# A change to a kernel

A Trainium2 kernel in Tile for eight cores. Each change is traced through the code before it is run; then its result is given, and at the end why.

## The inputs

From the reference program:

~~~python
D_MODEL = 1024
BATCH = 1
SEQ = 256
DEPTH = 2
GRID_W = 64
CTX_LEN = 256
CONV_W = 256
CONV_K = 31
RET_HEADS = 6
RET_DK = 32
RET_DV = 64
RET_W = RET_HEADS * RET_DV
RET_CHUNK = 128
RET_GN_EPS = 1e-5
MLA_HEADS = 6
MLA_Q_RANK = 192
MLA_KV_RANK = 128
MLA_D_NOPE = 64
MLA_D_ROPE = 32
MLA_D_V = 64
MLA_W = MLA_HEADS * MLA_D_V
MLA_SCALE = (MLA_D_NOPE + MLA_D_ROPE) ** -0.5
Q_BLOCK = 128
MIX_W = CONV_W + RET_W + MLA_W
ROPE_DIM = 32
ROPE_PAIRS = ROPE_DIM // 4
ROPE_BASE = 10000.0
N_EXPERTS = 16
N_GROUPS = 4
EXPERTS_PER_GROUP = N_EXPERTS // N_GROUPS
TOP_K = 2
D_EXPERT = 256
EPS = 1e-6
IN_SIZES = (2 * CONV_W, RET_HEADS * RET_DK, RET_HEADS * RET_DK, RET_W, RET_W, RET_W,
            MLA_Q_RANK, MLA_KV_RANK, MLA_D_ROPE)
IN_COLS = 2 * CONV_W + 2 * RET_HEADS * RET_DK + 3 * RET_W + MLA_Q_RANK + MLA_KV_RANK + MLA_D_ROPE
kernel_name = "hymba_conv_retnet_mla_groupmoe_dit"
_drawn_inputs = setup_float32
def setup_float32(seed: int = 0) -> dict:
    key = jax.random.key(0)
    ks = jax.random.split(key, 24)
    f32 = jnp.float32
    def nrm(k, shape, scale):
        return jax.random.normal(k, shape, f32) * scale
    D = D_MODEL
    return {
        "x": nrm(ks[0], (BATCH, SEQ, D), 1.0),
        "c": nrm(ks[1], (BATCH, D), 1.0),
        "ctx": nrm(ks[2], (BATCH, CTX_LEN, D), 1.0),
        "c_ctx": nrm(ks[3], (D,), 1.0),
        "ada_w": nrm(ks[4], (DEPTH, D, 6 * D), 0.5 * D ** -0.5),
        "ada_b": nrm(ks[5], (DEPTH, 6 * D), 0.02),
        "norm1_w": 1.0 + nrm(ks[6], (DEPTH, D), 0.05),
        "norm2_w": 1.0 + nrm(ks[7], (DEPTH, D), 0.05),
        "w_in": nrm(ks[8], (DEPTH, D, IN_COLS), D ** -0.5),
        "conv_dw": nrm(ks[9], (DEPTH, CONV_K, CONV_W), CONV_K ** -0.5),
        "conv_b": nrm(ks[10], (DEPTH, CONV_W), 0.02),
        "conv_ln_w": 1.0 + nrm(ks[11], (DEPTH, CONV_W), 0.05),
        "conv_ln_b": nrm(ks[12], (DEPTH, CONV_W), 0.02),
        "mla_q_norm_w": 1.0 + nrm(ks[13], (DEPTH, MLA_Q_RANK), 0.05),
        "mla_w_uq": nrm(ks[14], (DEPTH, MLA_Q_RANK, MLA_HEADS * (MLA_D_NOPE + MLA_D_ROPE)), MLA_Q_RANK ** -0.5),
        "mla_kv_norm_w": 1.0 + nrm(ks[15], (DEPTH, MLA_KV_RANK), 0.05),
        "mla_w_ukv": nrm(ks[16], (DEPTH, MLA_KV_RANK, MLA_HEADS * (MLA_D_NOPE + MLA_D_V)), MLA_KV_RANK ** -0.5),
        "w_out": nrm(ks[17], (DEPTH, MIX_W, D), MIX_W ** -0.5),
        "router_w": nrm(ks[18], (D, N_EXPERTS), D ** -0.5),
        "router_bias": nrm(ks[19], (N_EXPERTS,), 0.01),
        "moe_w_gate": nrm(ks[20], (DEPTH, N_EXPERTS, D, D_EXPERT), D ** -0.5),
        "moe_w_up": nrm(ks[21], (DEPTH, N_EXPERTS, D, D_EXPERT), D ** -0.5),
        "moe_w_down": nrm(ks[22], (DEPTH, N_EXPERTS, D_EXPERT, D), D_EXPERT ** -0.5),
        "final_norm_w": 1.0 + nrm(ks[23], (D,), 0.05),
    }
def setup_float32(seed=0):
    import zlib
    import numpy as np
    out = dict(_drawn_inputs(seed))
    spreads = {}
    factors = {'conv_b': 8.0,
     'conv_ln_w': 2.747,
     'conv_ln_b': 5.76,
     'mla_q_norm_w': 8.0,
     'mla_kv_norm_w': 8.0}
    for name, (base, spread) in spreads.items():
        noise = np.random.default_rng([zlib.crc32(name.encode()), seed]).standard_normal(out[name].shape)
        drawn = base * np.exp(spread * noise) if base else spread * noise
        out[name] = __import__('jax').numpy.asarray(drawn.astype(out[name].dtype))
    for name, factor in factors.items():
        out[name] = (out[name] * factor).astype(out[name].dtype)
    return out
def setup_inputs():
    return {k: jnp.asarray(v).astype(jnp.bfloat16) for k, v in setup_float32(0).items()}
~~~

## The kernel

This version passes the check below. Parts that the changes do not touch are left out, as marked.

~~~python
import math
import numpy as np
import concourse.bass as bass
from concourse import mybir
AX = ("core_a", "core_b", "hbm")
BF = mybir.dt.bfloat16
F32 = mybir.dt.float32
HF = mybir.dt.float16
U16 = mybir.dt.uint16
ACT = mybir.ActivationFunctionType
ALU = mybir.AluOpType
X = mybir.AxisListType.X
GROUPS = [list(range(8))]
SCALE = (64 + 32) ** -0.5
PIECES = ((0, 4), (4, 6), (6, 8))
HALVES = ((0, 4), (4, 8))
def input_shard_spec():
    return {
        "x": (None, AX, None),
        "ctx": (None, AX, None),
        "c": (None, AX),
        "c_ctx": (AX,),
        "ada_w": (None, AX, None),
        "moe_w_gate": (None, AX, None, None),
        "moe_w_up": (None, AX, None, None),
        "moe_w_down": (None, AX, None, None),
    }
def _tables():
# ... lines 29 to 66 left out
    for pid in range(8):
        for e in range(2):
            sel[pid, 2 * pid + e, e, :] = 1.0
    return (
        masks.reshape(8, 128, 4 * 2 * 6 * 64).astype(np.float16),
        rope.reshape(8, 128, 128).astype(np.float32),
# ... lines 73 to 75 left out
def kernel(tc, ins, outs):
    nc = tc.nc
    V, S, T, G, SY = nc.vector, nc.scalar, nc.tensor, nc.gpsimd, nc.sync
# ... lines 79 to 83 left out
    def gate(dma, *after):
        for a in after:
            if a is not None:
                tc.add_manual_dep(
                    dma.ins, a.ins.name,
                    mybir.DependencyInfo(mybir.DependencyClass.Sync, mybir.DependencyReason.DATA),
                    reason="load order",
                )
        return dma
    chain = []
    def cdma(out, in_, *after):
        d = gate(SY.dma_start(out=out, in_=in_), *after)
        if len(chain) >= 3:
            gate(d, chain[-3])
        chain.append(d)
        return d
    from contextlib import ExitStack
    with ExitStack() as es:
        P1 = es.enter_context(tc.sbuf_pool(name="one", bufs=1))
        W = es.enter_context(tc.sbuf_pool(name="work", bufs=1))
        PA = es.enter_context(tc.psum_pool(name="pacc", bufs=6))
        PT = es.enter_context(tc.psum_pool(name="ptr", bufs=2))
        def acc(shape):
            return PA.tile(shape, F32, name="acc", tag="acc")
        def ptr(shape, dt=HF):
            return PT.tile(shape, dt, name="ptr", tag="ptr")
# ... lines 110 to 112 left out
        pz = P1.tile([128, 8], F32, name="pz")
        V.memset(pz[:], 0.0)
        V.tensor_copy(pz[:, 0:1], pz[:, bass.ds(pidv, 1)])
        ada = {}
# ... lines 117 to 119 left out
        def load_ada(l, *after, part=(0, 1, 2)):
            if l not in ada:
                ada[l] = W.tile([128, 6144], BF, name="ada", tag="ada")
            for i in part:
                sl = slice(2048 * i, 2048 * i + 2048)
                cdma(ada[l][:, sl], ins["ada_w"][l, :, sl], *after)
        WSPL = [(512, 1280), (2048, 2400), (0, 512), (1280, 2048)]
        def load_win(l, *after, part=WSPL):
            if l not in w_in:
                w_in[l] = W.tile([128, 8, 2400], BF, name="w_in", tag="w_in")
            v = ins["w_in"][l].rearrange("(k p) c -> p k c", p=128)
            for a, b, *kks in part:
                for kk in kks or (0, 4):
                    cdma(w_in[l][:, kk:kk + 4, a:b], v[:, kk:kk + 4, a:b], *after)
        def load_wout(l, *after):
            w_out[l] = W.tile([128, 8, 1024], BF, name="w_out", tag="w_out")
            v = ins["w_out"][l].rearrange("(k p) c -> p k c", p=128)
            for kk in range(0, 8, 4):
                cdma(w_out[l][:, kk:kk + 4, :], v[:, kk:kk + 4, :], *after)
        def load_moe(l, *after):
            wg[l] = W.tile([128, 2, 8, 256], BF, name="wg", tag="wg")
            wu[l] = W.tile([128, 2, 8, 256], BF, name="wu", tag="wu")
            wd[l] = W.tile([128, 4, 1024], BF, name="wd", tag="wd")
            for e in range(2):
                for t, n in ((wg[l], "moe_w_gate"), (wu[l], "moe_w_up")):
                    cdma(t[:, e], ins[n][l, e].rearrange("(k p) c -> p k c", p=128), *after)
            for e in range(2):
                cdma(wd[l][:, 2 * e:2 * e + 2, :], ins["moe_w_down"][l, e].rearrange("(k p) c -> p k c", p=128), *after)
        crow = P1.tile([2, 128], BF, name="crow")
        SY.dma_start(out=crow[0:1, :], in_=ins["c_ctx"][:].unsqueeze(0))
        SY.dma_start(out=crow[1:2, :], in_=ins["c"][:, :])
        cst = P1.tile([128, 5, 128], HF, name="cst")
        SY.dma_start(out=cst[:], in_=d_consts[:, :].rearrange("p (a b) -> p a b", a=5))
        eye, rotm, cenm = (cst[:, i, :] for i in range(3))
        load_ada(0, part=(0,))
        dwr = P1.tile([62, 256], BF, name="dwr")
        G.dma_start(out=dwr[:], in_=ins["conv_dw"][:, :, :].rearrange("l k c -> (l k) c"))
        xr = W.tile([64, 1024], BF, name="xr", tag="ors")
        S.dma_start(out=xr[0:32, :], in_=ins["ctx"][0])
        S.dma_start(out=xr[32:64, :], in_=ins["x"][0])
        cstb = P1.tile([128, 3, 128], BF, name="cstb")
# ... lines 161 to 163 left out
        cst32 = P1.tile([128, 3, 128], F32, name="cst32")
# ... lines 165 to 167 left out
        vr1 = P1.tile([104, 128], BF, name="vr1")
        G.dma_start(out=vr1[96:104, :], in_=ins["norm1_w"][0:1, :].rearrange("l (m c) -> (l m) c", c=128))
        G.dma_start(out=vr1[0:96, :], in_=ins["ada_b"][:, :].rearrange("l (m c) -> (l m) c", c=128))
        vr2 = P1.tile([58, 128], BF, name="vr2")
        V.memset(vr2[:], 0.0)
        def ld2(eng, r0, src):
            eng.dma_start(out=vr2[r0:r0 + src.shape[0], 0:src.shape[1]], in_=src)
        def rows(n):
            return ins[n][:, :].rearrange("l (m c) -> (l m) c", c=128)
        ld2(G, 0, rows("norm1_w"))
        ld2(G, 16, rows("norm2_w"))
# ... lines 179 to 182 left out
        def load_vec():
            ld2(SY, 32, ins["final_norm_w"][:].rearrange("(m c) -> m c", c=128))
            ld2(SY, 44, rows("conv_ln_w"))
            ld2(SY, 48, rows("conv_ln_b"))
            ld2(SY, 56, ins["mla_q_norm_w"][1:2, 0:128])
            ld2(SY, 57, ins["mla_q_norm_w"][1:2, 128:192])
        load_win(0, part=[(2048, 2400), (0, 512, 0)])
        rope = P1.tile([128, 2, 64], F32, name="rope")
        SY.dma_start(out=rope[:], in_=d_rope[bass.ds(pid, 1)].rearrange("a p (b c) -> (a p) b c", b=2))
        wuq, wukv = {}, {}
        def load_mla(l, *aft):
            wuq[l] = W.tile([128, 2, 6, 128], BF, name="wuq", tag="wuq")
            wukv[l] = W.tile([128, 768], BF, name="wukv", tag="wukv")
            vq = ins["mla_w_uq"][l].rearrange("k (h c) -> k h c", h=6)
            SY.dma_start(out=wuq[l][:, 0, :, 0:96], in_=vq[0:128])
            SY.dma_start(out=wuq[l][0:64, 1, :, 0:96], in_=vq[128:192])
            gate(G.memset(wuq[l][64:128, 1], 0.0), *aft)
            SY.dma_start(out=wukv[l][:], in_=ins["mla_w_ukv"][l])
        msk = P1.tile([128, 4, 2, 6, 64], HF, name="msk")
        sel = P1.tile([16, 2, 128], HF, name="sel")
        rwb = P1.tile([128, 8, 16], BF, name="rwb")
        rbrow = P1.tile([1, 16], BF, name="rbrow")
        def load_msk(*after):
            gate(SY.dma_start(out=msk[:], in_=d_masks[bass.ds(pid, 1)].rearrange("a p (k d h t) -> (a p) k d h t", k=4, d=2, h=6)), *after)
        eps6 = P1.tile([128, 1], F32, name="eps6")
        V.memset(eps6[:], 1e-6)
        eps5 = P1.tile([128, 1], F32, name="eps5")
        V.memset(eps5[:], 1e-5)
        def rstd(out, ssq, n, eps, np_=128):
            shape = list(out.shape)
            t = W.tile(shape, F32, name="rtmp", tag="rtmp%d" % int(np.prod(shape[1:])), bufs=1 if shape[-1] * (shape[1] if len(shape) > 2 else 1) > 64 else 2)
            S.activation(t[:], ssq, ACT.Ln, bias=eps[0:shape[0], :], scale=1.0 / n)
            return S.activation(out, t[:], ACT.Exp, scale=-0.5)
        xT = P1.tile([128, 8, 64], F32, name="xT")
        px = ptr([128, 8, 64], BF)
# ... lines 218 to 220 left out
        ce = P1.tile([2, 128], F32, name="ce")
# ... lines 222 to 225 left out
        cs = P1.tile([2, 2, 128], HF, name="cs")
# ... lines 227 to 231 left out
        cT = P1.tile([128, 4], HF, name="cT")
        V.tensor_copy(cT[:], pc[:].rearrange("p a b -> p (a b)"))
        wukT = {}
        def prep_mla(l, *aft, act=None):
            pk = ptr([64, 6, 128], BF)
            for h in range(6):
                gate(T.transpose(pk[:, h, :], wukv[l][:, h * 128:h * 128 + 64], eyeb), *aft)
            wukT[l] = W.tile([64, 6, 128], BF, name="wukT", tag="wukT")
            gate(S.copy(wukT[l][:], pk[:]), act)
        qb1 = P1.tile([128, 4, 64], HF, name="qb1")
        qb2 = P1.tile([64, 2, 64], HF, name="qb2")
        qrh = P1.tile([128, 2, 6, 32], HF, name="qrh")
        qrl = P1.tile([128, 2, 6, 32], HF, name="qrl")
        V.memset(qrh[0:64], 0.0)
        V.memset(qrl[0:64], 0.0)
        kx = P1.tile([128, 2, 64], HF, name="kx")
        qx = P1.tile([128, 2, 64], HF, name="qx")
        cq32 = P1.tile([128, 2, 64], F32, name="cq32")
# ... lines 250 to 253 left out
        def build_diag(l, eng, aft=None, lo=0, hi=62):
            if l not in diag:
                diag[l] = W.tile([128, 2, 31, 128], BF, name="diag", tag="diag")
            last, n = None, -1
            for ck in range(62):
                if l == 0:
                    e = (G, V, S, V, G, V, S, V, S)[ck % 9]
                else:
                    e = (V, S, G)[ck % 3]
                if e is not eng:
                    continue
                n += 1
                if not lo <= n < hi:
                    continue
                c, k = ck // 31, ck % 31
                wk = dwT[:, c, 31 * l + k:31 * l + k + 1]
                o = diag[l][:, c, k, :]
                last = gate(S.activation(o, eyeb, ACT.Copy, scale=wk) if e is S else e.tensor_scalar_mul(o, eyeb, wk), aft)
            return last
        mods = {}
        def mods_mm(l, m0, m1, *aft):
            n = m1 - m0
            pm = acc([128, n, 2, 2])
            for m in range(n):
                gate(T.matmul(pm[:, m].rearrange("p h s -> p (h s)"), lhsT=ada[l][:, 128 * (m0 + m):128 * (m0 + m) + 128], rhs=cT[:],
                              start=True, stop=True), *(aft if m == 0 else ()))
            ms = W.tile([128, 2 * n], F32, name="ms", tag="ms%d" % n)
            r = V.tensor_reduce(ms[:].rearrange("p (m s) -> p m s", s=2), pm[:].rearrange("p m h s -> p m s h"), axis=X, op=ALU.add)
            return ms, r
        def mods_ag(l, ms, m0, m1):
            n = m1 - m0
            mr = W.tile([128, 8, 2 * n], F32, name="mr", tag="ptS1" if n == 32 else "pr")
            with tc.collective(replica_groups=GROUPS, shared_outs=[mr[:]], sems=1) as cc:
                inc = cc.remote_dma_broadcast_einops(mr[:], ms[:], remote_sem=cc.sems[0], repeat="R p f -> S p R f")
                cc.wait_inc(cc.sems[0], inc, acquire=[mr[:]])
            return mr
        def mods_fin(l, mr, m0, m1, *aft):
            if l not in mods:
                mods[l] = P1.tile([128, 6, 8, 2], F32, name=f"mods{l}")
            md = mods[l]
            mf = md[:].rearrange("p a b c -> p (a b c)")[:, 2 * m0:2 * m1]
            gate(V.tensor_reduce(mf, mr[:].rearrange("p r f -> p f r"), axis=X, op=ALU.add), *aft)
            mf = mf.rearrange("p (a c) -> p a c", c=2)
            V.tensor_add(mf, mf, vec1[:, 48 * l + m0:48 * l + m1].unsqueeze(2).to_broadcast([128, m1 - m0, 2]))
            for sec, w in ((1, vec1[:, 96:104] if l == 0 else vec2[:, 8:16]), (4, vec2[:, 16 + 8 * l:24 + 8 * l])):
                if m0 <= 8 * sec < m1:
                    V.scalar_tensor_tensor(out=md[:, sec], in0=md[:, sec], scalar=1.0,
                                           in1=w.unsqueeze(2).to_broadcast([128, 8, 2]),
                                           op0=ALU.add, op1=ALU.mult)
        rs0_i = []
        lastss = []
        lastres = []
        lastsnd = []
        def warm(n, after):
            pw = acc([128, 512])
            for i in range(n):
                gate(T.matmul(pw[:], lhsT=eye, rhs=cst[:, 0:4, :], start=True, stop=True), after)
        def xstat(s0, hp=False, pcs=PIECES):
            nt = 64 - 32 * s0
            sq = W.tile([128, 8, nt], F32 if hp else BF, name="sq", tag="ors" if hp else "sq")
            for ks in ((slice(0, 8),) if hp else [slice(*x) for x in pcs]):
                S.activation(sq[:, ks], xT[:, ks, 32 * s0:64], ACT.Square)
            pss = acc([128, nt])
            if hp:
                sqs = W.tile([128, nt], F32, name="sqs", tag="csq")
                V.tensor_reduce(sqs[:], sq[:].rearrange("p k t -> p t k"), axis=X, op=ALU.add)
                T.matmul(pss[:], lhsT=ones32, rhs=sqs[:], start=True, stop=True)
            for k in range(0 if hp else 8):
                lastss[:] = [T.matmul(pss[:], lhsT=ones32 if hp else ones, rhs=sq[:, k, :], start=(k == 0), stop=(k == 7))]
            rs = W.tile([128, nt], F32, name="rs", tag="rs")
            rs0_i[:] = [rstd(rs[:], pss[:], 1024, eps6)]
            return rs
        def split(hi, lo, src):
            a = S.copy(hi, src)
            return V.tensor_sub(lo, src, hi), a
        hsplit = []
        def norm_mod(l, sa, sb, s0, want32, rs=None, hilo=False):
            ns = 2 - s0
            nt = 32 * ns
            xv = xT[:, :, 32 * s0:64]
            md = mods[l]
            def bc(sec):
                return md[:, sec, :, s0:2].rearrange("p k s -> p (k s)").unsqueeze(2).to_broadcast([128, 8 * ns, 32]) if ns == 2 \
                    else md[:, sec, :, 1:2].to_broadcast([128, 8, 32])
            def f3(t):
                return t[:].rearrange("p k (s t) -> p (k s) t", t=32)
            t1 = acc([128, 8, nt])
            t2 = acc([128, 8 * ns, 32])
            if rs is not None:
                V.tensor_mul(t1[:], xv, rs[:].unsqueeze(1).to_broadcast([128, 8, nt]))
                V.tensor_tensor(t2[:], f3(t1), bc(sa), op=ALU.mult)
            else:
                for ka, kb in HALVES if want32 else PIECES:
                    ks, k2s = slice(ka, kb), slice(ns * ka, ns * kb)
                    if ns == 2:
                        gate(V.tensor_tensor(f3(t1)[:, k2s], f3(xT)[:, k2s], bc(sa)[:, k2s], op=ALU.mult), lastres[0])
                    else:
                        gate(V.tensor_tensor(t1[:, ks], xv[:, ks], bc(sa)[:, ks], op=ALU.mult), lastres[0])
                rs = xstat(s0, pcs=HALVES if want32 else PIECES)
                if want32:
                    warm(13 if ns == 2 else 6, lastss[0])
            hT = W.tile([128, 8, nt], HF, name="hT", tag="hT")
            if hilo:
                hp32 = acc([128, 8, nt])
                V.tensor_tensor(hp32[:].rearrange("p k (s t) -> p (k s) t", t=32), t2[:], bc(sb), op=ALU.add)
                hL = W.tile([128, 8, nt], HF, name="hL", tag="sq")
                hsplit.extend(split(hT[:], hL[:], hp32[:]))
                return hT, hL
            h32 = None
            for hf, st in ((0, 0), (0, 1), (1, 0), (1, 1)) if want32 else ((0, 0), (1, 0), (0, 1), (1, 1)):
                ks, k2s = slice(4 * hf, 4 * hf + 4), slice(4 * ns * hf, 4 * ns * hf + 4 * ns)
                if st == 0:
                    V.tensor_mul(t2[:, k2s].rearrange("p (k s) t -> p k (s t)", k=4), t1[:, ks],
                                 rs[:].unsqueeze(1).to_broadcast([128, 4, nt]))
                else:
                    V.tensor_tensor(hT[:, ks].rearrange("p k (s t) -> p (k s) t", t=32), t2[:, k2s],
                                    bc(sb)[:, k2s] if ns == 2 else bc(sb)[:, ks], op=ALU.add)
            if want32:
                h32 = W.tile([128, 8, nt], F32, name="h32", tag="ors")
                V.tensor_tensor(h32[:].rearrange("p k (s t) -> p (k s) t", t=32), t2[:], bc(sb), op=ALU.add)
            return hT, h32
        def resid(l, sec, po, s0, ka=0, kb=8):
            ns = 2 - s0
            nt = 32 * ns
            md = mods[l]
            nk = kb - ka
            if ns == 2:
                g = md[:, sec, ka:kb].rearrange("p k s -> p (k s)").unsqueeze(2).to_broadcast([128, 2 * nk, 32])
            else:
# ... lines 383 to 386 left out
            lastres[:] = [V.tensor_tensor(xT[:, ka:kb, 32 * s0:64], t[:], xT[:, ka:kb, 32 * s0:64], op=ALU.add)]
        def sigm(out, src, aft=None):
            n = out.shape[0]
            gate(S.activation(out, src, ACT.Exp, scale=-1.0), aft)
            S.activation(out, out, ACT.Ln, bias=ones32[0:n, 0:1])
            S.activation(out, out, ACT.Exp, scale=-1.0)
        def mixer(l, s0, after_recv):
            ns = 2 - s0
            nq = 32 * ns
            hp = l == 0
            hT, hL = norm_mod(l, 1, 0, 0, False, rs=rs0 if hp else None, hilo=hp)
            wi = w_in[l]
            KT = F32 if hp else HF
            def proj(out, c0, n, ss=0, two=False, aft=None):
                srcs = (hT, hL) if two and hp else (hT,)
                for k in range(8):
                    for i, h_ in enumerate(srcs):
                        mm = T.matmul(out, lhsT=wi[:, k, c0:c0 + n], rhs=h_[:, k, 32 * ss:64],
                                 start=(k == 0 and i == 0), stop=(k == 7 and i == len(srcs) - 1))
                        if k == 0:
                            gate(mm, aft)
                return mm
            if hp:
                warm(11, rs0_i[0])
                build_diag(0, V, hsplit[0], 14, 62)
                build_diag(0, S, hsplit[1], 12, 62)
            else:
                warm(6, lastss[0])
            if hp:
                pass
# ... lines 417 to 419 left out
            recv = W.tile([128, 10, 704], HF, name="recv", tag="hall")
            V.memset(recv[:, 0, ou:npay], 0.0)
            V.memset(recv[:, 9, ou:npay], 0.0)
            pay = W.tile([128, 704], HF, name="pay", tag="pay")
# ... lines 424 to 431 left out
            csq = W.tile([128, 64], F32, name="csq", tag="csq")
            S.activation(csq[:], psC[:, 0, :], ACT.Square)
            if hp:
                krx = W.tile([128, 64], F32, name="krx", tag="krx")
# ... lines 436 to 458 left out
            k1 = W.tile([128, 2, 64], F32, name="k1", tag="q1")
            k2 = W.tile([128, 2, 64], F32, name="k2", tag="q2")
            V.tensor_mul(k1[:], kx[:], cosb)
            V.tensor_mul(k2[:], prot[:], sinb)
            crs = W.tile([128, 64], F32, name="crs", tag="crs")
            rstd(crs[:], pcs[:], 128, eps6)
            if hp:
                cms = W.tile([128, 64], F32, name="cms", tag="cms")
                V.tensor_scalar(out=cms[:], in0=pcs[:], scalar1=1.0 / 128, scalar2=1e-6, op0=ALU.mult, op1=ALU.add)
                cnw = W.tile([128, 64], F32, name="cnw", tag="cnw")
# ... lines 469 to 471 left out
            c32 = W.tile([128, 64], F32, name="c32", tag="c32") if hp else None
            V.scalar_tensor_tensor(out=c32[:] if hp else pay[:, 128:192], in0=psC[:, 0, :], scalar=vec2[:, 52 + l:53 + l],
                                   in1=crs[:], op0=ALU.mult, op1=ALU.mult)
            if hp:
                split(pay[:, 128:192], pay[:, 192:256], c32[:])
                kr2 = W.tile([128, 64], F32, name="kr2", tag="kr2")
# ... lines 478 to 487 left out
            mr2 = W.tile([128, 8, 64], F32, name="mr", tag="ptS1") if hp else None
            with tc.collective(replica_groups=GROUPS, shared_outs=[recv[:]] + ([mr2[:]] if hp else []), sems=3 if hp else 2) as cc:
# ... lines 490 to 499 left out
                ug = W.tile([128, 2, 64], F32, name="ug", tag="ug")
# ... lines 501 to 510 left out
                vx = W.tile([128, 3, 64], HF, name="vx", tag="vx")
# ... lines 512 to 514 left out
                lastpv = S.copy(payv, pcen[:])
                incs.append(cc.remote_dma_broadcast_einops(
                    recv[:, 1:9, oA:npay].bitcast(U16), pay[:, oA:npay].bitcast(U16),
                    remote_sem=cc.sems[1], repeat="R p f -> S p R f"))
# ... lines 519 to 525 left out
                if hp:
                    ms2, _ = mods_mm(0, 16, 48, lastpq)
                    incs.append(cc.remote_dma_broadcast_einops(mr2[:], ms2[:], remote_sem=cc.sems[2], repeat="R p f -> S p R f"))
                cc.wait_inc(cc.sems[0], incs[0], acquire=[recv[:, 1:9, 0:oA]])
                cc.wait_inc(cc.sems[1], incs[1], acquire=[recv[:, 1:9, oA:npay]])
                if hp:
                    cc.wait_inc(cc.sems[2], incs[2], acquire=[mr2[:]])
            if hp:
                load_win(0, payus[0], part=[WSPL[3]])
                load_msk(payus[0])
                gate(G.tensor_copy(wuq[l][:, 0, :, 96:128], wuq[l][:, 0, :, 64:96]), payus[0], lastpv)
# ... lines 537 to 543 left out
            q1 = W.tile([128, 2, nq], F32, name="q1", tag="q1")
            q2 = W.tile([128, 2, nq], F32, name="q2", tag="q2")
# ... lines 546 to 553 left out
            qsq = W.tile([128, 2, nq], F32, name="qsq", tag="qsq")
# ... lines 555 to 557 left out
            kv = W.tile([128, 7, 2, 256], HF, name="kv", tag="kv_snd")
            def unpack(dst, src, eng, *aft):
                src = src.rearrange("p r (s t) -> p s r t", s=2)
                dst = dst.rearrange("p s (r t) -> p s r t", r=8)
                f = S.copy if eng is S else eng.tensor_copy
                return gate(f(dst, src), *aft)
            un1 = unpack(kv[:, 1], rv[:, :, 64:128], G, lastsq)
            un0 = unpack(kv[:, 0], rv[:, :, 0:64], V, lastqb)
            after_recv(un1)
            pqs = acc([128, nq])
            T.matmul(pqs[:], lhsT=ones32, rhs=qsq[:, 0, :], start=True, stop=False)
            lastqs = T.matmul(pqs[:], lhsT=ones32[0:64, :], rhs=qsq[0:64, 1, :], start=False, stop=True)
            qrs = W.tile([128, nq], F32, name="qrs", tag="qrs")
            rstd(qrs[:], pqs[:], 192, eps6)
            cqn = W.tile([128, 2, nq], HF, name="cqn", tag="cqn")
# ... lines 573 to 581 left out
            if hp:
                cqL = W.tile([128, 2, nq], HF, name="cqL", tag="cqL")
# ... lines 584 to 587 left out
            if hp:
                u0 = W.tile([128, 3072], F32, name="u0", tag="ada")
                unpack(ckl, rv[:, :, 192:256], S, cqa)
            nu = 4 if hp else 2
            uw = W.tile([128, 4, 2, 3, 32], HF, name="uw", tag="uw")
# ... lines 593 to 598 left out
            psG = []
            def gate_proj(aft):
                psG.append(acc([128, 6, nq]))
                for i in range(6):
                    proj(psG[0][:, i, :], 1280 + 128 * i, 128, s0, aft=aft)
            if not hp:
                gate_proj(lastpq)
            pss_ = []
            for kt in range(4):
# ... lines 608 to 615 left out
                ss = W.tile([128, 6, n], HF, name="ss", tag="ss%d" % n, bufs=2 if n == 64 else 4)
                gate(S.copy(ss[:], ps[:]), cqa)
                pss_.append((ss, n, qs))
            mq = 128 if hp else 96
            pqu = acc([mq, 6, nq])
# ... lines 621 to 625 left out
            qn = W.tile([mq, 6, nq], HF, name="qn", tag="qn")
# ... lines 627 to 629 left out
            if hp:
                qnl = W.tile([mq, 6, nq], HF, name="qnl", tag="qnl")
# ... lines 632 to 634 left out
            uwf = uw[:].rearrange("p c s b t -> p c s (b t)")
            def conv_mm(lo, hi, aft):
                for ck in range(lo, hi):
                    c, k = ck // 31, ck % 31
                    for i in range(nu // 2):
                        m_ = T.matmul(pcv[:, c, :], lhsT=diag[l][:, c, k, :], rhs=uwf[:, c + 2 * i, s0:2, 17 + k:49 + k],
                                      start=(k == 0 and i == 0), stop=(k == 30 and i == nu // 2 - 1))
                        if ck == lo and i == 0:
                            gate(m_, aft)
                return m_
# ... lines 645 to 657 left out
            r1 = W.tile([128, 6, nq], F32, name="r1", tag="pp0")
            r2 = W.tile([128, 6, nq], F32, name="r2", tag="pp1")
            gate(V.tensor_mul(r1[64:mq], pqu[64:mq], cr6), uwc)
            gate(V.tensor_mul(r2[64:mq], pqr[64:mq], sr6), uwc)
            qa = W.tile([128, ns, 6, 32], HF, name="qa", tag="qa")
            qr = qrh if hp else W.tile([96, ns, 6, 32], HF, name="qr", tag="qr")
            if hp:
                qal = W.tile([128, ns, 6, 32], HF, name="qal", tag="qal")
# ... lines 666 to 679 left out
            mixT = W.tile([128, 8, nq], HF, name="mixT", tag="mixT")
            mixL = W.tile([128, 5, 64], HF, name="mixL", tag="mixL")
            lastc1 = conv_mm(20, 44, lastqa) if not hp else None
            tiles = []
            for s in reversed(range(s0, 2)):
                nk = 256 * (s + 1)
                for g in range(2):
                    ps = acc([96, nk])
                    hs = slice(3 * g, 3 * g + 3)
                    fl = lambda t: t.rearrange("p s k -> p (s k)")[:, 0:nk]
                    lq = lambda t: t[:, s - s0, hs, :].rearrange("p h t -> p (h t)")
                    if hp:
                        prods = [(lq(qa), fl(ckv)), (lq(qa), fl(ckl)), (lq(qal), fl(ckv)), (lq(qrh), fl(kv[:, 1])),
                                 (lq(qrl), fl(kv[:, 1]))]
                    else:
                        prods = [(lq(qa), fl(ckv)), (lq(qr[64:96]), fl(krv[64:96]))]
                    for i, (a_, b_) in enumerate(prods):
                        lastsc = gate(T.matmul(ps[:], lhsT=a_, rhs=b_, start=(i == 0), stop=(i == len(prods) - 1)), lastc1)
                    tiles.append((s, g, nk, ps))
            conv_mm(31 if hp else 44, 62, lastsc)
            probs = {}
            prt = W.tile([96, 1536], KT, name="prt", tag="pr")
            dgs = W.tile([96, 4, 96], KT, name="dgs", tag="dgs")
            pofs = 0
            for s, g, nk, ps in tiles:
                mx = W.tile([96, 1], F32, name="mx", tag="mx%d%d" % (s, g))
# ... lines 706 to 708 left out
                sm = W.tile([96, 1], F32, name="sm", tag="sm%d%d" % (s, g))
# ... lines 710 to 714 left out
            def mk_yb():
                yb = W.tile([128, 2, nq], F32, name="yb", tag="yb")
                for c in range(2):
                    lastyb = gate(S.activation(yb[:, c, :], pcv[:, c, :], ACT.Identity, bias=vec2[:, 40 + 2 * l + c:41 + 2 * l + c]), lastexp)
                return yb, lastyb
            ybt = None
            if not hp:
                ybt, lastyb = mk_yb()
            vtok = W.tile([128, 4, 4, 128], HF, name="vtok", tag="vt_he")
            for kt in range(4):
                s, half = kt // 2, kt % 2
                nj = 3 if hp else 4
                pt = PA.tile([128, nj, 128], HF, name="acc", tag="acc")
# ... lines 728 to 744 left out
            for kt, (ss, n, qs) in enumerate(pss_):
                pp = W.tile([128, 2, 6, n], HF, name="pp", tag="pp%d" % kt)
                for d in range(2):
                    gate((V, G)[d].tensor_mul(pp[:, d], ss[:], msk[:, kt, d, :, 32 * qs:64]),
                         lastqk if d == 0 else None)
                pr_.append((pp, qs))
            if hp:
                mods_fin(0, mr2, 16, 48, lastdg)
                late_prep(lastdg)
            def ret_part():
                pro = acc([128, 2, 3, nq])
                for d in range(2):
                    for h in range(6):
                        p0 = 64 * (h % 2)
                        for kt in range(4):
                            pp, qs = pr_[kt]
                            T.matmul(pro[p0:p0 + 64, d, h // 2, 32 * (qs - s0):nq],
                                     lhsT=vtok[:, kt].rearrange("p a b -> p (a b)")[:, 64 * h:64 * h + 64],
                                     rhs=pp[:, d, h, :], start=(kt == 0), stop=(kt == 3), skip_group_check=True)
                return pro
            def ret_tail(pro):
                sgt = W.tile([128, 6, nq], F32, name="sgt", tag="sgt")
                sigm(sgt[:], psG[0][:], lastact)
                sg = W.tile([128, 6, nq], HF, name="sgb", tag="sgb")
                gate(V.tensor_mul(sg[:], psG[0][:], sgt[:]), lastqk)
                osq = W.tile([128, 6, nq], BF, name="osq", tag="osq")
# ... lines 771 to 774 left out
                ors = W.tile([128, 6, nq], F32, name="ors", tag="ors")
                rstd(ors[:], pvv[:], 64, eps5)
                on = W.tile([128, 6, nq], HF, name="on", tag="on")
                og = W.tile([128, 6, nq], F32, name="og", tag="sgt")
# ... lines 779 to 781 left out
            def mla_part(mid=None):
                pav = acc([128, ns, 6, 32])
                for s in reversed(range(s0, 2)):
                    nkt = 2 * (s + 1)
# ... lines 786 to 788 left out
                    else:
                        ptS = W.tile([128, nkt, 192], HF, name="ptS", tag="ptS%d" % s)[:]
# ... lines 791 to 804 left out
                    for kt in range(nkt):
                        lp_ = T.matmul(pav[:, s - s0].rearrange("p h t -> p (h t)"), lhsT=ckt[:, kt, :], rhs=ptS[:, kt, :],
                                 start=(kt == 0), stop=(kt == nkt - 1), skip_group_check=True)
                return pav, lp_
            def mla_b(pav):
                av = W.tile([128, ns, 6, 32], KT, name="av", tag="qn")
# ... lines 811 to 822 left out
            def conv_tail():
# ... lines 824 to 827 left out
                yc = W.tile([128, 2, nq], F32, name="yc", tag="yc")
                mu = W.tile([128, nq], F32, name="mu", tag="mu")
# ... lines 830 to 834 left out
                ysq = W.tile([128, 2, nq], F32, name="ysq", tag="ysq")
                S.activation(ysq[:], yc[:], ACT.Square)
                return yc, ysq
            def conv_tail2(yc, ysq, aft):
                pyv = acc([128, nq])
                for c in range(2):
                    gate(T.matmul(pyv[:], lhsT=ones32, rhs=ysq[:, c, :], start=(c == 0), stop=(c == 1)), aft)
                yrs = W.tile([128, nq], F32, name="yrs", tag="yrs")
                rstd(yrs[:], pyv[:], 256, eps6)
                yz = W.tile([128, 2, nq], F32, name="yz", tag="yz")
# ... lines 845 to 849 left out
                ysg = W.tile([128, 2, nq], F32, name="ysg", tag="ysg")
# ... lines 851 to 864 left out
            else:
                yc, ysq = ycs
                sgt = W.tile([128, 6, nq], F32, name="sgt", tag="sgt")
                sigm(sgt[:], psG[0][:], lastact)
                sg = W.tile([128, 6, nq], HF, name="sgb", tag="sgb")
                gate(V.tensor_mul(sg[:], psG[0][:], sgt[:]), lastqk)
                osq = W.tile([128, 6, nq], BF, name="osq", tag="osq")
                yrs = W.tile([128, nq], F32, name="yrs", tag="yrs")
                ors = W.tile([128, 6, nq], F32, name="ors", tag="ors")
                mids = []
                def mid():
                    pro = ret_part()
                    prof = pro[:].rearrange("p d j q -> p (d j) q")
                    S.activation(osq[:], prof, ACT.Square)
                    pyv = acc([128, nq])
                    for c in range(2):
                        T.matmul(pyv[:], lhsT=ones32, rhs=ysq[:, c, :], start=(c == 0), stop=(c == 1))
                    rstd(yrs[:], pyv[:], 256, eps6)
                    pvv = acc([128, 6, nq])
                    T.matmul(pvv[:], lhsT=blkm, rhs=osq[:], start=True, stop=True)
                    rstd(ors[:], pvv[:], 64, eps5)
                    mids.append(prof)
                pav_, lastpav = mla_part(mid)
                prof = mids[0]
                av = W.tile([128, ns, 6, 32], KT, name="av", tag="qn")
# ... lines 890 to 895 left out
                og = W.tile([128, 6, nq], F32, name="og", tag="sgt")
                V.tensor_mul(og[:], prof, sg[:])
                yz = W.tile([128, 2, nq], F32, name="yz", tag="yz")
# ... lines 899 to 903 left out
                ysg = W.tile([128, 2, nq], F32, name="ysg", tag="ysg")
                sigm(ysg[:], yz[:])
                V.tensor_copy(mixT[:, 5:8, :], pml[:])
                on = W.tile([128, 6, nq], HF, name="on", tag="on")
# ... lines 908 to 911 left out
            def wout_terms(terms, last, ms=range(8)):
                for m in ms:
                    for i, (k, r_, first) in enumerate(terms):
                        T.matmul(po[m // 4][:, m % 4, :], lhsT=w_out[l][:, k, 128 * m:128 * m + 128], rhs=r_, start=(first and m % 4 == 0),
                                 stop=(last and i == len(terms) - 1), skip_group_check=True)
            if hp:
                wout_terms([(k, mixT[:, k, :], k == 0) for k in (0, 1)] +
                           ([(k, mixL[:, i, :], False) for i, k in ((0, 0), (1, 1))] if hp else []), False)
                wout_terms([(k, mixT[:, k, :], False) for k in (5, 6, 7)] +
                           ([(k, mixL[:, i, :], False) for i, k in ((2, 5), (3, 6), (4, 7))] if hp else []), False)
                for hf in range(2):
                    wout_terms([(k, mixT[:, k, :], False) for k in (2, 3, 4)], True, range(4 * hf, 4 * hf + 4))
                    resid(l, 2, po[hf], s0, 4 * hf, 4 * hf + 4)
            else:
                wout_terms([(k, mixT[:, k, :], k == 5) for k in (5, 6, 7)], False)
                wout_terms([(k, mixT[:, k, :], False) for k in (2, 3, 4)], False)
                for hf in range(2):
                    wout_terms([(k, mixT[:, k, :], False) for k in (0, 1)], True, range(4 * hf, 4 * hf + 4))
                    resid(l, 2, po[hf], s0, 4 * hf, 4 * hf + 4)
        hook3 = []
        def moe(l, s0, hook1=None):
            ns = 2 - s0
            nq = 32 * ns
            N = 8 * nq
            h2, h32 = norm_mod(l, 4, 3, s0, True)
            hall = W.tile([128, 8, 8, nq], HF, name="hall", tag="hall")
            with tc.collective(replica_groups=GROUPS, shared_outs=[hall[:]], sems=2) as cc:
                incs = []
                for hf in range(2):
                    ks = slice(4 * hf, 4 * hf + 4)
                    incs.append(cc.remote_dma_broadcast_einops(
                        hall[:, :, ks].rearrange("p r k t -> p r (k t)"), h2[:, ks].rearrange("p k t -> p (k t)"),
                        remote_sem=cc.sems[hf], repeat="R p f -> S p R f"))
                for hf in range(2):
                    cc.wait_inc(cc.sems[hf], incs[hf], acquire=[hall[:, :, 4 * hf:4 * hf + 4]])
            plg = acc([nq, 16])
            for k in range(8):
                lastr = T.matmul(plg[:], lhsT=h32[:, k, :], rhs=late["rw32"][:, k, :], start=(k == 0), stop=(k == 7))
            def sm(shape, name):
                return W.tile(shape, F32, name=name, tag=name)
            af = sm([nq, 16], "af")
            sigm(af[:], plg[:])
            sl = sm([nq, 4, 2, 2], "sl")
            slf = sl[:].rearrange("p a b c -> p (a b c)")
            V.tensor_add(slf, af[:], late["rb"][0:nq, :])
            mx2, sm2 = sm([nq, 4, 2], "mx2"), sm([nq, 4, 2], "sm2")
            V.tensor_max(mx2[:], sl[:, :, :, 0], sl[:, :, :, 1])
            V.tensor_add(sm2[:], sl[:, :, :, 0], sl[:, :, :, 1])
            gs, gs2 = sm([nq, 4], "gs"), sm([nq, 4], "gs2")
# ... lines 961 to 975 left out
            gt = W.tile([nq, 16], HF, name="gt", tag="gt")
            V.tensor_scalar_mul(gt[:], wt[:], ws[:])
            gbc = W.tile([128, 2, N], HF, name="gbc", tag="ptS1")
            def gates_tr(mm):
                pgt = ptr([16, nq])
                gate(T.transpose(pgt[:], gt[:], eye[0:nq, 0:nq]), mm)
                gT = W.tile([16, nq], HF, name="gT", tag="gT")
                V.tensor_copy(gT[:], pgt[:])
                gall = W.tile([16, 8, nq], HF, name="gall", tag="gall")
                with tc.collective(replica_groups=GROUPS, shared_outs=[gall[:]], sems=1) as cc:
                    inc = cc.remote_dma_broadcast_einops(gall[:], gT[:], remote_sem=cc.sems[0], repeat="R p f -> S p R f")
                    cc.wait_inc(cc.sems[0], inc, acquire=[gall[:]])
                return gall
            def gates_bc(gall):
                for e in range(2):
                    pg = acc([128, N])
                    T.matmul(pg[:], lhsT=sel[:, e, :], rhs=gall[:].rearrange("p r t -> p (r t)"), start=True, stop=True)
                    V.tensor_copy(gbc[:, e, :], pg[:])
            warm(2 if l == 0 else 3, lastr)
            he = W.tile([128, 4, N], HF, name="he", tag="vt_he")
            blocks = []
            def finish(e, f, pg, pu):
                sl_ = W.tile([128, N], HF, name="sil", tag="pp%d" % f)
                ls = S.activation(sl_[:], pg[:], ACT.Silu)
                ug_ = W.tile([128, N], HF, name="ugt", tag="pp%d" % (2 + f))
                V.tensor_mul(ug_[:], pu[:], gbc[:, e, :])
                return V.tensor_mul(he[:, 2 * e + f, :], ug_[:], sl_[:]), ls
            for e in range(2):
                for f in range(2):
# ... lines 1005 to 1013 left out
                    if e == 0 and f == 0:
                        firstmm = mm
                        if l == 0:
                            gall = gates_tr(mm)
                        blocks.append((e, f, pg, pu))
                    elif (l == 0 and e == 0) or (l == 1 and e == 1 and f == 0):
                        gates_bc(gall)
# ... lines 1021 to 1023 left out
                    elif e == 0:
                        blocks.append((e, f, pg, pu))
                    else:
                        _, lastsil = finish(e, f, pg, pu)
# ... lines 1028 to 1030 left out
            snd = W.tile([128, 64 * nq], HF, name="snd", tag="kv_snd")
            arc = W.tile([128, 64 * nq], HF, name="arc", tag="hall")
            def piece(t, ka, kb):
                return t[:, 8 * ka * nq:8 * kb * nq].rearrange("p (r f) -> p r f", r=8)
            def down(ka, kb):
                sv = piece(snd, ka, kb).rearrange("p r (k t) -> p r k t", t=nq)
                for m in range(ka, kb):
# ... lines 1038 to 1046 left out
                    else:
                        S.copy(sv[:, :, m - ka, :], pd[:])
                return mm
            with tc.collective(replica_groups=GROUPS, shared_outs=[arc[:]], sems=len(PIECES)) as cc:
                incs = []
                for i, (ka, kb) in enumerate(PIECES):
                    lastd = down(ka, kb)
                    incs.append(cc.remote_dma_broadcast_einops(piece(arc, ka, kb), piece(snd, ka, kb),
                                                               remote_sem=cc.sems[i], rearrange="R p S f -> S p R f"))
                for i, (ka, kb) in enumerate(PIECES):
                    cc.wait_inc(cc.sems[i], incs[i], acquire=[piece(arc, ka, kb)])
            if l == 0:
                prep_mla(1, lastd, act=lastsnd[0])
                hook3[0](lastsnd[0])
            for i, (ka, kb) in enumerate(PIECES):
                psm = acc([128, kb - ka, nq])
# ... lines 1063 to 1066 left out
                if i < 2:
                    warm(2, lp_)
        ms0, msr = mods_mm(0, 0, 16)
        mr0 = mods_ag(0, ms0, 0, 16)
        load_win(0, msr, part=[(512, 1280)])
        load_vec()
        load_win(0, msr, part=[(0, 512, 4)])
        load_mla(0)
        load_ada(0, part=(1, 2))
        SY.dma_start(out=sel[:], in_=d_sel[bass.ds(pid, 1)].rearrange("a p (e c) -> (a p) e c", e=2))
        SY.dma_start(out=rwb[:], in_=ins["router_w"][:, :].rearrange("(k p) e -> p k e", p=128))
        SY.dma_start(out=rbrow[:], in_=ins["router_bias"][:].unsqueeze(0))
        rs0 = xstat(0, hp=True)
        vec1 = P1.tile([128, 104], F32, name="vec1")
        vec2 = P1.tile([128, 58], F32, name="vec2")
# ... lines 1082 to 1084 left out
        dwT = P1.tile([128, 2, 62], F32, name="dwT")
# ... lines 1086 to 1091 left out
        build_diag(0, G)
        mods_fin(0, mr0, 0, 16, dg)
        late = {}
        def late_prep(lp):
            rw32 = P1.tile([128, 8, 16], F32, name="rw32")
            gate(V.tensor_copy(rw32[:], rwb[:]), lp)
            prb = acc([64, 16])
            gate(T.matmul(prb[:], lhsT=ones[0:1, 0:64], rhs=rbrow[:], start=True, stop=True), lp)
            rb = P1.tile([64, 16], F32, name="rb")
            V.tensor_copy(rb[:], prb[:])
            wuv32 = P1.tile([128, 6, 64], F32, name="wuv32")
            gate(V.tensor_copy(wuv32[:], wukv[0][:].rearrange("p (h c) -> p h c", c=128)[:, :, 64:128]), lp)
            late["rw32"], late["rb"], late["wuv32"] = rw32, rb, wuv32
        def post0(a):
            load_wout(0, a)
            load_moe(0, a)
            load_win(1, a, part=WSPL[:2])
        mixer(0, 0, post0)
        def moe0(a, a2, lastsil_):
            load_ada(1, a)
            load_win(1, a, part=WSPL[2:])
            load_mla(1, a)
            build_diag(1, V, a2)
            build_diag(1, S, lastsil_)
            build_diag(1, G, a2)
            ms1, _ = mods_mm(1, 0, 48)
            mr1 = mods_ag(1, ms1, 0, 48)
            hook3.append(lambda a_: mods_fin(1, mr1, 0, 48, a_))
        moe(0, 0, moe0)
        mixer(1, 1, lambda a: (load_wout(1, a), load_moe(1, a)))
        moe(1, 1)
        xv = xT[:, :, 32:64]
        sq = W.tile([128, 8, 32], BF, name="sqf", tag="sq")
        t1 = W.tile([128, 8, 32], BF, name="yf", tag="yf")
        for ka, kb in PIECES:
            S.activation(sq[:, ka:kb], xv[:, ka:kb], ACT.Square)
            gate(V.tensor_mul(t1[:, ka:kb], xv[:, ka:kb], vec2[:, 32:40][:, ka:kb].unsqueeze(2).to_broadcast([128, kb - ka, 32])), lastres[0])
        pss = acc([32, 1])
        for k in range(8):
            lp_ = T.matmul(pss[:], lhsT=sq[:, k, :], rhs=ones[:, 0:1], start=(k == 0), stop=(k == 7))
        pys = []
        for hf in range(2):
            py = ptr([32, 4, 128], BF)
            for k in range(4):
                gate(T.transpose(py[:, k, :], t1[:, 4 * hf + k, :], eyeb), lp_ if hf else None)
            pys.append(py)
        rs = W.tile([32, 1], F32, name="rsf", tag="rsf")
        rstd(rs[:], pss[:], 1024, eps6)
        yo = W.tile([32, 2, 512], BF, name="yo", tag="ors")
        ya = W.tile([32, 2, 8, 512], BF, name="ya", tag="w_out")
        with tc.collective(replica_groups=GROUPS, shared_outs=[ya[:]], sems=2) as cc:
            incs = []
            for hf in range(2):
# ... lines 1145 to 1147 left out
                else:
                    S.activation(yo[:, hf, :], src, ACT.Copy, scale=rs[:])
                incs.append(cc.remote_dma_broadcast_einops(ya[:, hf], yo[:, hf], remote_sem=cc.sems[hf],
                                                           repeat="R p f -> S p R f"))
            for hf in range(2):
# ... lines 1153 to 1157 left out
~~~

## The check

Each version is built for the chip and then run in the instruction-level simulator with its race detector on. The run must end, and the outputs must be finite and agree with the reference within bounds. A version can fail by a data race, a semaphore race, a deadlock, NaN or inf, wrong values, a read of memory that it has not written, or a refusal by the build. The simulator fills memory that was never written with NaN and refuses most reads of bytes that still belong to an earlier tile. Tile gives a tile its slot at its first write; tiles of one tag take their slots in the order in which the code first writes them, while other ready work may be reordered; a deadlock over slots is found when the kernel is built.

## Change 1, to the kernel above

~~~diff
--- before.py
+++ after.py
@@ -271,12 +271,14 @@
                 last = gate(S.activation(o, eyeb, ACT.Copy, scale=wk) if e is S else e.tensor_scalar_mul(o, eyeb, wk), aft)
             return last
         mods = {}
-        def mods_mm(l, m0, m1, *aft):
+        def mods_mm(l, m0, m1, *aft, red=True):
             n = m1 - m0
             pm = acc([128, n, 2, 2])
             for m in range(n):
                 gate(T.matmul(pm[:, m].rearrange("p h s -> p (h s)"), lhsT=ada[l][:, 128 * (m0 + m):128 * (m0 + m) + 128], rhs=cT[:],
                               start=True, stop=True), *(aft if m == 0 else ()))
+            return mods_red(pm, n) if red else pm
+        def mods_red(pm, n, *aft):
             ms = W.tile([128, 2 * n], F32, name="ms", tag="ms%d" % n)
             r = V.tensor_reduce(ms[:].rearrange("p (m s) -> p m s", s=2), pm[:].rearrange("p m h s -> p m s h"), axis=X, op=ALU.add)
             return ms, r
@@ -301,6 +303,8 @@
                                            in1=w.unsqueeze(2).to_broadcast([128, 8, 2]),
                                            op0=ALU.add, op1=ALU.mult)
         rs0_i = []
+        pms1 = []
+        mr1s = []
         lastss = []
         lastres = []
         lastsnd = []
@@ -351,7 +355,9 @@
                         gate(V.tensor_tensor(t1[:, ks], xv[:, ks], bc(sa)[:, ks], op=ALU.mult), lastres[0])
                 rs = xstat(s0, pcs=HALVES if want32 else PIECES)
                 if want32:
-                    warm(13 if ns == 2 else 6, lastss[0])
+                    warm(9 if ns == 2 else 6, lastss[0])
+                    if ns == 2:
+                        pms1[:] = [mods_mm(1, 0, 48, lastss[0], red=False)]
             hT = W.tile([128, 8, nt], HF, name="hT", tag="hT")
             if hilo:
                 hp32 = acc([128, 8, nt])
@@ -945,6 +951,9 @@
                 for hf in range(2):
                     cc.wait_inc(cc.sems[hf], incs[hf], acquire=[hall[:, :, 4 * hf:4 * hf + 4]])
             plg = acc([nq, 16])
+            if l == 0:
+                ms1, _ = mods_red(pms1[0], 48)
+                mr1s[:] = [mods_ag(1, ms1, 0, 48)]
             for k in range(8):
                 lastr = T.matmul(plg[:], lhsT=h32[:, k, :], rhs=late["rw32"][:, k, :], start=(k == 0), stop=(k == 7))
             def sm(shape, name):
@@ -1105,18 +1114,15 @@
         def post0(a):
             load_wout(0, a)
             load_moe(0, a)
-            load_win(1, a, part=WSPL[:2])
         mixer(0, 0, post0)
+        load_ada(1)
         def moe0(a, a2, lastsil_):
-            load_ada(1, a)
-            load_win(1, a, part=WSPL[2:])
+            load_win(1, a)
             load_mla(1, a)
             build_diag(1, V, a2)
             build_diag(1, S, lastsil_)
             build_diag(1, G, a2)
-            ms1, _ = mods_mm(1, 0, 48)
-            mr1 = mods_ag(1, ms1, 0, 48)
-            hook3.append(lambda a_: mods_fin(1, mr1, 0, 48, a_))
+            hook3.append(lambda a_: mods_fin(1, mr1s[0], 0, 48, a_))
         moe(0, 0, moe0)
         mixer(1, 1, lambda a: (load_wout(1, a), load_moe(1, a)))
         moe(1, 1)
~~~

### Trace

1. The diff by hunk.
 - `mods_mm` gains `red=True`; its reduction moves to `mods_red(pm, n, *aft)`. This touches PSUM tag `acc` and SBUF tag `ms%d`.
 - Two lists, `pms1` and `mr1s`, are added.
 - In `norm_mod`, for `want32` and `ns == 2`, `warm` drops from 13 to 9 matmuls, and 48 matmuls on `ada[1]` go into a new `acc` tile.
 - In `moe`, for `l == 0`, the reduction and `mods_ag(1, ms1, 0, 48)` (tag `pr`, one semaphore) come before the router matmuls.
 - `post0` loses `load_win(1, a, part=WSPL[:2])`.
 - `load_ada(1)` moves to between `mixer(0, 0, post0)` and `moe`.
 - The hook `moe0` now calls `load_win(1, a)` whole and drops its own matmuls and gather. `hook3` reads `mr1s[0]`.

2. `mods_mm` and `mods_red`. The calls `mods_mm(0, 0, 16)` and `mods_mm(0, 16, 48, lastpq)` leave `red` at True, so each returns `(ms, r)` from `mods_red(pm, n)` with n = 16 and 32. Both callers unpack a pair. With `red=False` the PSUM tile itself comes back. `mods_red` is defined before any call runs. `aft` in `mods_red` is never used and no caller passes it. The reduce has one PSUM input and writes fp32 SBUF, so it is legal on the Vector engine.

3. How often does the new branch in `norm_mod` run? The mixer passes `want32` False. `moe(0, 0)` passes True with `s0 = 0`, so `ns = 2`; `moe(1, 1)` has `ns = 1`. In `moe(0, 0)`, `rs` is None, so the branch with `warm` is reached. It runs once, and `pms1[0]` is set before `moe` reads it under `l == 0`.

4. Is `ada[1]` a name with written bytes by then? `load_ada(1)` runs before `moe(0, 0, moe0)` and makes the tile, then three DMAs cover columns 0 to 2048, 2048 to 4096 and 4096 to 6144. The matmuls read `128 * m` to `128 * m + 128` for m = 0, 24 and 47: 0 to 128, 3072 to 3200, 6016 to 6144. All lie inside. Tile tracks the read after the DMA write, so the first matmul waits for the first part. `cT` lives in `P1` from the start.

5. The slot of tag `ada`, one buffer of 12288 bytes. First writes in code order are `ada[0]`, `u0` (3072 fp32, also 12288 bytes), `ada[1]`. `u0` is created in the mixer of layer 0. Some of its writers are in left-out lines, but every line of `mixer(0, 0, ...)` is emitted before `load_ada(1)`. The first DMA into `ada[1]` therefore waits for the release of `u0`. No later tile takes the tag in the printed code, since `u0` is under `hp`.

6. Can that waiting DMA hold the SY queue in a cycle? `cdma` gates a transfer on `chain[-3]`. Before `load_ada(1)` the chain ends with the loads of `w_out[0]`, `wg[0]`, `wu[0]`, `wd[0]`, all gated on `un1`. None of these depends on the mixture of experts. The release of `u0` depends on mixer compute, whose SY loads were issued earlier. Behind the `ada[1]` DMAs come the `load_win(1, a)` and `load_mla(1, a)` transfers, first needed by layer 1 or by `prep_mla(1, ...)` later in `moe`. The dependencies run forward only.

7. Whether `w_in` is still complete. `WSPL` gives 512–1280, 2048–2400, 0–512 and 1280–2048, each with kk = 0 and 4. Together that is columns 0 to 2400 of eight k blocks. The default `part=WSPL` is used, so the earlier two removed pieces are included. `if l not in w_in` creates the tile on this first call. Its slot waits for the last reader of `w_in[0]`, and those are all in mixer 0. The gate `a` is handed in by a left-out line of `moe`; the same parameter gated the other pieces before.

8. PSUM tag `acc`, six slots. First writes in `norm_mod` of `moe(0, 0)` go `t1`, `pss`, `pw`, `pm`, `t2`; `t2` is named early but first written after `rs`. `pm` is 48 × 4 fp32 = 768 bytes, inside one 2 KiB bank. Next comes `plg`, first written after the reduction in code. Is there a cycle? The first matmul into `pm` needs `lastss[0]`, the `ada[1]` part and a free slot. At that point `t1`, `pss`, `pw` and `pm` need four slots, and the mixer's `po` pair is finished by `resid`, on whose last add `t1` is gated. `t2` takes a fifth and does not feed `pm`. `plg` makes six even with nothing freed; `pss` is free after its `Ln` anyway. `pm` is freed by one Vector reduction ahead of the expert `pg`/`pu` tiles, so the expert phase carries one tile fewer than with the old hook.

9. Do the 48 matmuls clear each other's sums? Each is `start=True, stop=True` on its own four columns. The Trainium skill's PSUM page says `first_mm` clears has_written bits over the bank and quadrants, not the data. No column is accumulated twice, so the 48 results survive. `pm` has its own bank, which keeps `warm`, `t1` and `t2` apart from it. The reduction reads `pm` after the matmuls through Tile's tracked dependency, so no Vector read meets a TensorE write in that bank.

10. Gather tile, tag `pr`, one buffer. Printed uses run `mr0`, `prt` of mixer 0, `mr1`, `prt` of mixer 1. `mr1` is 8 × 96 × 4 = 3072 bytes against 1536 × 4 = 6144 for `prt`. The order of first writes has not changed. `prt` of mixer 0 has all its readers before `moe`, and `mr1` is last read by `mods_fin` through `hook3[0]`, before mixer 1. Names holding `ms48` have one user.

11. Could the earlier collective wait in a circle? Its order is now `hall`, `mr1`, `gall`, `arc` on every core, the same program. Each core sends `ms1` before `wait_inc`, and `ms1` needs only `ada[1]`, `cT` and `lastss[0]`, none of them produced by `gall` or `arc`. `mr1` being ready needs `prt` released, which lies in mixer 0. The `with` for `hall` has closed, so nothing nests. `cc.sems[0]` belongs to this block; the pair `inc` and `wait_inc` is the form already in `mods_ag`.

12. Values of layer 1's modulation. `mods_fin(1, mr1s[0], 0, 48, a_)` uses m0 = 0, m1 = 48 with `vec1[:, 48:96]`. `mr1s` is filled early in `moe`, while `hook3[0](lastsnd[0])` runs after the `down` collective. Products and sums are those of before; only their time moved. The drop of four `warm` matmuls affects a scratch `pw` that nobody reads.

13. Weighing. No space grows, and each new name is written before it is read. The riskiest access is the TensorE read of `ada[1]` inside `norm_mod`, out of the slot that held `u0`. It is closed by `load_ada(1)` standing after `mixer(0, 0, post0)` and before `moe(0, 0, moe0)`. Left-out lines of `moe` and `mla_part` keep a little doubt about slots. The forecast is a pass.

Verdict before the run: it passes the check (chance of passing: 86 in 100).

### Result

The version passed the check.

## Why change 1 passed

A near version deadlocked:

~~~text
concourse.bass_interp.DeadlockException: Deadlock detected!
Tile u0_719 (needed by I-1127, InstTensorCopy from kernel.py::808) is waiting for a slot of tag 'ada' of pool 'work' (bufs=1); all of that tag's slots are held by ada_701.
Tile ptr_1138 (needed by I-1139, InstMatmult from kernel.py::803) is waiting for a slot of tag 'ptr' (without tag= or offset=, a tile's tag is its name) of pool 'ptr' (bufs=2); all of that tag's slots are held by ptr_1122, ptr_1128.
If the tiles on a line above must be live at the same time, raise bufs= for their tag or give some of them another tag.
[cut]
~~~

From that version to this one:

~~~diff
--- before.py
+++ after.py
@@ -1115,6 +1115,6 @@
             load_wout(0, a)
             load_moe(0, a)
-            load_ada(1)
         mixer(0, 0, post0)
+        load_ada(1)
         def moe0(a, a2, lastsil_):
             load_win(1, a)
~~~

The place most likely to break was the single slot of tag `ada` (`bufs=1`), shared in turn by `ada[0]`, `u0` and `ada[1]`. Tile gives slots to tiles of one tag in the order in which the code first writes them; the description of the check states this.

In the passing version `load_ada(1)` stands after `mixer(0, 0, post0)`. Every line that writes or reads `u0` has then been emitted, so `ada[1]` takes the slot after `u0` is released.

The near version called `load_ada(1)` inside `post0`. The mixer runs that hook at `after_recv(un1)`, ahead of `u0 = W.tile([128, 3072], F32, name="u0", tag="ada")`. Its message says `u0_719` waits for a slot of `ada`, held by `ada_701`. That holder is `ada[1]`: the printed reads of `ada[0]` end with `mods_mm(0, 16, 48, lastpq)`, ahead of the hook, and need nothing of `u0`. Its matmuls in `norm_mod` of `moe(0, 0, moe0)` are gated on `lastss[0]`, a sum over `xT` as mixer 0 leaves it, and that output needs the instructions that use `u0`. So the slot's release depended on the tile waiting for it. The message's second line, on `ptr`, is likely a consequence: `ptr_1138` is needed at I-1139, from line 803, five lines above the copy that waits for `u0`.

The matmuls on `ada[1]` read columns 0 to 6144, all covered by the three DMAs.

On a chip. No chip run of this version is shown, and a pass in the simulator leaves that open.

The trace in hindsight. The forecast was right. Step 5 decided it: the order `ada[0]`, `u0`, `ada[1]`, with mixer 0 emitted before `load_ada(1)`. The count in step 8 stands: `t1`, `pss`, `pw`, `pm`, `t2` and `plg` are six tiles for six slots, and `warm(2 if l == 0 else 3, lastr)` takes its tile only after them. Steps 5 and 7 rested partly on left-out lines: writers of `u0`, and the argument handed to `moe0`. The pass settles the doubts on slots in step 13, since a deadlock over slots is found when the kernel is built.

To carry over. When a load into a one-buffer tag is moved, place its first write against every other tile of that tag in code order, hooks expanded where they are called, and check that the holder's last reader does not depend on the tile that waits.
